# A change to a kernel

A Trainium2 kernel in raw Bass for eight cores. Each change is traced through the code before it is run; then its result is given, and at the end why.

## The inputs

From the reference program:

~~~python
D_MODEL = 1024
BATCH = 8
SEQ = 2048
DEPTH = 4
GRID_W = 64
HEAD_DIM = 64
N_Q_HEADS = 8
N_KV_HEADS = 2
Q_GROUP = N_Q_HEADS // N_KV_HEADS
ATTN_DIM = N_Q_HEADS * HEAD_DIM
KV_DIM = N_KV_HEADS * HEAD_DIM
Q_BLOCK = 128
ROPE_THETA = 10000.0
ROPE_AXIS_DIM = HEAD_DIM // 2
CONV_HEADS = 8
CONV_DIM = CONV_HEADS * HEAD_DIM
IN_DIM = ATTN_DIM + 2 * KV_DIM + 3 * CONV_DIM
MIX_DIM = ATTN_DIM + CONV_DIM
POOL_WINDOWS = (2, 4, 8, 16)
POOL_GROUP = D_MODEL // len(POOL_WINDOWS)
D_FF = 2816
N_EVEN = (DEPTH + 1) // 2
N_ODD = DEPTH // 2
RMS_EPS = 1e-6
kernel_name = "hybrid_attn_shortconv_pool_convffn_encoder"
def setup_inputs(seed: int = 0) -> dict:
    key = jax.random.key(seed)
    ks = jax.random.split(key, 12)
    f32 = jnp.float32
    x = jax.random.normal(ks[0], (BATCH, SEQ, D_MODEL), f32)
    norm_g = 1.0 + 0.05 * jax.random.normal(ks[1], (DEPTH, 4, D_MODEL), f32)
    mix_w_in = jax.random.normal(ks[2], (N_EVEN, D_MODEL, IN_DIM), f32) * D_MODEL ** -0.5
    q_norm_g = 1.0 + 0.05 * jax.random.normal(ks[3], (N_EVEN, HEAD_DIM), f32)
    k_norm_g = 1.0 + 0.05 * jax.random.normal(ks[4], (N_EVEN, HEAD_DIM), f32)
    sconv_w = jax.random.normal(ks[5], (N_EVEN, 3, CONV_DIM), f32) * 3 ** -0.5
    mix_w_out = jax.random.normal(ks[6], (N_EVEN, MIX_DIM, D_MODEL), f32) * MIX_DIM ** -0.5
    pool_w = jax.random.normal(ks[7], (N_ODD, len(POOL_WINDOWS), POOL_GROUP, POOL_GROUP), f32) * POOL_GROUP ** -0.5
    pool_scale = 1.0 + 0.1 * jax.random.normal(ks[8], (N_ODD, D_MODEL), f32)
    ffn_w_up = jax.random.normal(ks[9], (DEPTH, D_MODEL, 2 * D_FF), f32) * D_MODEL ** -0.5
    ffn_conv_w = jax.random.normal(ks[10], (DEPTH, 3, 2 * D_FF), f32) * 3 ** -0.5
    ffn_w_down = jax.random.normal(ks[11], (DEPTH, D_FF, D_MODEL), f32) * D_FF ** -0.5
    return {"x": x, "norm_g": norm_g, "mix_w_in": mix_w_in, "q_norm_g": q_norm_g,
            "k_norm_g": k_norm_g, "sconv_w": sconv_w, "mix_w_out": mix_w_out,
            "pool_w": pool_w, "pool_scale": pool_scale, "ffn_w_up": ffn_w_up,
            "ffn_conv_w": ffn_conv_w, "ffn_w_down": ffn_w_down}
~~~

## The kernel

This version passes the check below. Parts that the changes do not touch are left out, as marked.

~~~python
import itertools
from contextlib import ExitStack
import numpy as np
import concourse.bass as bass
import concourse.mybir as mybir
from concourse.bass_utils import run_bass_kernel_spmd
F32 = mybir.dt.float32
BF16 = mybir.dt.bfloat16
AF = mybir.ActivationFunctionType
ALU = mybir.AluOpType
S = 2048
D = 1024
NCH = 8
DFF = 2816
NFC = 22
DEPTH = 4
EPS = 1e-6
NIN = 18
SB_BASE = 16512
SB_END = 229344
GR = 32
PERM64 = np.array([(d + 16) if (d % 32) < 16 else (d - 16) for d in range(64)])
POOL_W = (2, 4, 8, 16)
TABLE = {AF.Gelu_apprx_tanh: "gelu", AF.Exp: "exp", AF.Ln: "exp"}
class PrmLayout:
    def __init__(self):
        self.n = 0
        self.off = {}
    def add(self, name, ncols):
        self.off[name] = self.n
        self.n += ncols
def make_prm_layout():
    L = PrmLayout()
# ... lines 34 to 52 left out
PL = make_prm_layout()
def fm(vec, nchunk):
    return np.ascontiguousarray(vec.reshape(nchunk, 128).T)
# ... lines 56 to 107 left out
    def cols_for_heads(base, heads):
        return np.concatenate([base + h * 64 + np.arange(64) for h in heads])
# ... lines 110 to 122 left out
def pack_w_out(w):
    return np.ascontiguousarray(w.reshape(8, 128, 8, 128).transpose(2, 1, 0, 3).reshape(8, 128, 1024))
def pack_w_up(w):
    u = w[:, :DFF].reshape(8, 128, NFC, 128)
    g = w[:, DFF:].reshape(8, 128, NFC, 128)
    ug = np.stack([u, g], axis=3)
    return np.ascontiguousarray(ug.transpose(2, 1, 0, 3, 4).reshape(NFC, 128, 2048))
def pack_w_dn(w):
    return np.ascontiguousarray(w.reshape(2, 11, 128, 8, 128).transpose(3, 0, 2, 1, 4).reshape(16, 128, 1408))
def pack_w_pool(w):
    return np.ascontiguousarray(w.reshape(4, 2, 128, 256).transpose(2, 0, 1, 3).reshape(128, 2048))
class View:
    __slots__ = ("ap", "space", "lo", "hi", "p0", "p1")
    def __init__(self, ap, space, lo, hi, p0, p1):
        self.ap, self.space, self.lo, self.hi, self.p0, self.p1 = ap, space, lo, hi, p0, p1
class Buf:
    def __init__(self, t, space, off, ncols, es):
        self.t, self.space, self.off, self.ncols, self.es = t, space, off, ncols, es
    def __call__(self, c0, c1, p0=0, p1=128):
        assert 0 <= c0 < c1 <= self.ncols, (c0, c1, self.ncols)
        return View(self.t[p0:p1, c0:c1], self.space, self.off + c0 * self.es, self.off + c1 * self.es, p0, p1)
class Op:
    __slots__ = ("idx", "eng", "fn", "deps", "edges", "is_dma", "dsem", "dval", "signal", "sigval", "cost", "table", "rank", "begin")
class Heap:
    def __init__(self):
        self.a = []
    def push(self, x):
        a = self.a
        a.append(x)
        i = len(a) - 1
        while i > 0:
            up = (i - 1) >> 1
            if a[up] <= x:
                break
            a[i] = a[up]
            i = up
        a[i] = x
# ... lines 160 to 178 left out
COMPUTE = ("pe", "act", "dve", "pool")
class Prog:
# ... lines 181 to 188 left out
        self.at = {"sb": [[set() for _ in range(nsb)] for _ in range(2)],
                   "ps": [[set() for _ in range(nps)] for _ in range(2)]}
# ... lines 191 to 195 left out
    def alloc(self, ncols, dtype, name=None):
        es = 4 if dtype == F32 else 2
        nbytes = (ncols * es + 31) // 32 * 32
        off = self.sb_top
        self.sb_top += nbytes
        assert self.sb_top <= SB_END, f"SBUF overflow {self.sb_top}"
        self.nbuf += 1
        t = self.nc.alloc_sbuf_tensor_at(f"{name or 'b'}_{self.nbuf}", [128, ncols], dtype, offset=off)
        return Buf(t, "sb", off, ncols, es)
    def alloc_at(self, off, ncols, dtype, name=None):
        es = 4 if dtype == F32 else 2
        self.nbuf += 1
        t = self.nc.alloc_sbuf_tensor_at(f"{name or 'b'}_{self.nbuf}", [128, ncols], dtype, offset=off)
        return Buf(t, "sb", off, ncols, es)
    def meeting(self, space, h, g0, g1):
        out = set()
        for cell in self.at[space][h][g0:g1]:
            out |= cell
        return out
    def note(self, space, h, g0, g1, who):
        key = (g0, g1)
        had = self.rd[space][h].get(key)
        if had is None:
            self.rd[space][h][key] = list(who)
            for g in range(g0, g1):
                self.at[space][h][g].add(key)
        else:
            had.extend(who)
    def add(self, eng, fn, reads=(), writes=(), dma=None, cost=100.0, table=None):
        if self.record:
            op = Op()
# ... lines 227 to 231 left out
        op.idx = len(self.ops)
# ... lines 233 to 239 left out
        op.cost = cost
# ... lines 241 to 247 left out
        def rng(v):
            if v.space == "ps":
                return (v.lo // 2048) * (2048 // GR), ((v.hi + 2047) // 2048) * (2048 // GR)
            return v.lo // GR, (v.hi + GR - 1) // GR
        def halves(v):
            return [h for h in range(2) if (h == 0 and v.p0 < 64) or (h == 1 and v.p1 > 64)]
# ... lines 254 to 287 left out
        deps = []
# ... lines 289 to 300 left out
        op.deps = deps
# ... lines 302 to 327 left out
        def settle(i, only):
            for q in succ[i]:
                near = ops[i].eng == "pe" and ops[q].eng == "pe"
                if near != only:
                    continue
                left[q] -= 1
                if left[q] == 0:
                    ready[ops[q].eng].push((ops[q].rank, q))
# ... lines 336 to 365 left out
    def emit(self):
        nc = self.nc
        with ExitStack() as st:
            esem = {e: st.enter_context(nc.semaphore(f"s_{e}")) for e in COMPUTE}
            dsem = {k: st.enter_context(nc.semaphore(f"d_{k}")) for k in self.dma_counts}
# ... lines 371 to 419 left out
            with nc.Block() as block:
                @block.tensor
                def _(e):
                    run("pe", e)
                @block.scalar
                def _(e):
                    run("act", e)
                @block.vector
                def _(e):
                    run("dve", e)
                @block.gpsimd
                def _(e):
                    run("pool", e)
                @block.sync
                def _(e):
                    run("sp", e)
def width(v):
    n = 1
    for k in v.ap.shape[1:]:
        n *= k
    return n
def act_ns(out, ptrs):
    return 110.0 + 90.0 * ptrs + 0.833 * width(out)
def dve_ns(out, psum):
    return (200.0 if psum else 160.0) + 1.042 * width(out)
def pool_ns(out):
    return 120.0 + 2.33 * width(out)
WMAX = 688
class Sub:
    def __init__(self, parent, base, ncols):
        self.parent, self.base, self.ncols = parent, base, ncols
    def __call__(self, c0, c1, p0=0, p1=128):
        assert 0 <= c0 < c1 <= self.ncols
        return self.parent(self.base + c0, self.base + c1, p0, p1)
class DummyBuf:
    def __call__(self, c0, c1, p0=0, p1=128):
        return View(None, "sb", 0, 0, p0, p1)
class Builder:
    def __init__(self, layers, plan=None):
        self.layers = layers
# ... lines 460 to 463 left out
        P = Prog(nc)
        P.record = plan is None
        self.P = P
        dt = nc.dram_tensor
        self.d_x = dt("xT", [NCH, 128, S], F32, kind="ExternalInput").ap()
# ... lines 469 to 477 left out
        pst = nc.alloc_psum_tensor("ps", [128, 4096], F32)
# ... lines 479 to 485 left out
        self.cst = P.alloc(8, F32, "cst")
# ... lines 487 to 506 left out
        WB = WMAX + 24
# ... lines 508 to 520 left out
    def nxt(self, name, of):
        k = self.turn.get(name, -1) + 1
        self.turn[name] = k
        return of[k % len(of)]
    def unit(self, u, h, off=0):
        ap = self.ps.t[0:128, u * 1024:(u + 1) * 1024].rearrange("p (a c) -> p a c", a=2)[:, :, off:off + h]
        return View(ap, "ps", u * 4096, u * 4096 + 4096, 0, 128)
    def two(self, v):
        return View(v.ap.rearrange("p (a c) -> p a c", a=2), v.space, v.lo, v.hi, v.p0, v.p1)
    def fit(self, u, n, v):
        if n <= 512:
            return self.bank(2 * u, 0, n), v
        return self.unit(u, n // 2), self.two(v)
    def bank(self, b, c0=0, c1=512, p0=0, p1=128):
        return self.ps(b * 512 + c0, b * 512 + c1, p0, p1)
    def pc(self, name, c=0):
        o = PL.off[name] + c
        return self.prm(o, o + 1)
    def xt(self, c, t0, t1):
        return self.xT(c * S + t0, c * S + t1)
    def ht(self, c, t0, t1):
        return self.hT(c * self.HW + t0 + 16, c * self.HW + t1 + 16)
    def dma_key(self, base):
        self.uid += 1
        return f"{base}{self.uid}"
    def mm(self, out, lhsT, rhs, start, stop, cost=None):
        self.P.add("pe", lambda e: e.matmul(out.ap, lhsT.ap, rhs.ap, start=start, stop=stop),
                   reads=[lhsT, rhs], writes=[out],
                   cost=max(60.0, 2.5 + width(out) / 2.4) if cost is None else cost)
    def act(self, out, in_, func, bias=None, scale=1.0):
        reads = [in_]
        kw = {}
        if bias is not None:
            reads.append(bias)
            kw["bias"] = bias.ap
        if isinstance(scale, View):
            reads.append(scale)
            kw["scale"] = scale.ap
        else:
            kw["scale"] = float(scale)
        op = self.P.add("act", lambda e: e.activation(out=out.ap, in_=in_.ap, func=func, **kw),
                   reads=reads, writes=[out], cost=act_ns(out, len(reads) - 1), table=TABLE.get(func))
        op.rank = op.idx + self.P.bias + self.act_bias
    def ew_ns(self, eng, out, ins):
        if eng == "pool":
            return pool_ns(out)
        return dve_ns(out, any(v.space == "ps" for v in ins))
    def tt(self, eng, out, in0, in1, op):
        self.P.add(eng, lambda e: e.tensor_tensor(out=out.ap, in0=in0.ap, in1=in1.ap, op=op),
                   reads=[in0, in1], writes=[out], cost=self.ew_ns(eng, out, (in0, in1)))
    def stt(self, eng, out, in0, scalar, in1, op0, op1):
        reads = [in0, in1]
        if isinstance(scalar, View):
            reads.append(scalar)
            sc = scalar.ap
        else:
            sc = float(scalar)
        self.P.add(eng, lambda e: e.scalar_tensor_tensor(out=out.ap, in0=in0.ap, scalar=sc, in1=in1.ap, op0=op0, op1=op1),
                   reads=reads, writes=[out], cost=self.ew_ns(eng, out, (in0, in1)) + 40.0)
    def ts(self, eng, out, in0, s1, op0, s2=None, op1=None):
        reads = [in0]
        a1 = s1
        if isinstance(s1, View):
            reads.append(s1)
            a1 = s1.ap
        a2 = s2
        if isinstance(s2, View):
            reads.append(s2)
            a2 = s2.ap
        if op1 is None:
            self.P.add(eng, lambda e: e.tensor_scalar(out=out.ap, in0=in0.ap, scalar1=a1, scalar2=None, op0=op0),
                       reads=reads, writes=[out], cost=self.ew_ns(eng, out, (in0,)))
        else:
            self.P.add(eng, lambda e: e.tensor_scalar(out=out.ap, in0=in0.ap, scalar1=a1, scalar2=a2, op0=op0, op1=op1),
                       reads=reads, writes=[out], cost=self.ew_ns(eng, out, (in0,)))
    def recip(self, out, in_):
        self.P.add("dve", lambda e: e.reciprocal(out=out.ap, in_=in_.ap), reads=[in_], writes=[out], cost=100.0 + 6.37 * width(out))
    def memset(self, eng, out, val):
        self.P.add(eng, lambda e: e.memset(out.ap, val), writes=[out])
    def copy(self, eng, out, in_):
        self.P.add(eng, lambda e: e.tensor_copy(out=out.ap, in_=in_.ap), reads=[in_], writes=[out],
                   cost=self.ew_ns(eng, out, (in_,)))
    def shuffle(self, out, in_):
        mask = [(k + 16) % 32 for k in range(32)]
        self.P.add("dve", lambda e: e.stream_shuffle(out=out.ap, in_=in_.ap, mask=mask), reads=[in_], writes=[out],
                   cost=dve_ns(out, False) + 60.0)
    def dma_in(self, queue, out, src_ap, key):
        self.P.add(queue, lambda e: e.dma_start(out=out.ap, in_=src_ap), writes=[out], dma=key,
                   cost=width(out) * 128 * 4 / 180.0)
    def dma_out(self, queue, dst_ap, in_, key):
        return self.P.add(queue, lambda e: e.dma_start(out=dst_ap, in_=in_.ap), reads=[in_], dma=key, cost=width(in_) * 128 * 4 / 180.0)
    WRING_BYTES = 16384
    W_AHEAD = 10
    W_NSEM = 12
    def w_init(self):
        self.wbase = self.P.alloc(self.WRING_BYTES // 2, BF16, "wring")
        self.w_reqs = []
        self.w_next_get = 0
        self.w_next_issue = 0
        self.w_head = 0
        self.w_items = {}
        self.w_bufcache = {}
        self.w_semlast = {}
    def w_get(self, src_fn, ncols):
        if self.plan is None:
            self.w_reqs.append((src_fn, ncols))
            return self.dummy
        i = self.w_next_get
        self.w_next_get += 1
        assert self.plan[i][1] == ncols
        self.w_fill()
        assert i in self.w_items, "weight ring too small for live set"
        return self.w_items[i][2]
    def w_release(self, buf):
        if self.plan is None:
            return
        for k in [k for k in self.w_items if k < self.w_next_get and self.w_items[k][2] is buf]:
            del self.w_items[k]
        self.w_fill()
    def w_fill(self):
        while self.w_next_issue < len(self.plan) and self.w_next_issue < self.w_next_get + self.W_AHEAD:
            j = self.w_next_issue
            src_fn, ncols = self.plan[j]
            size = ncols * 2
            lo = self.w_head
            wrapped = 0
            while wrapped < 2:
                if lo + size > self.WRING_BYTES:
                    lo = 0
                    wrapped += 1
                hit = [b for (a, b, _, _) in self.w_items.values() if lo < b and a < lo + size]
                if not hit:
                    break
                lo = max(hit)
            if wrapped == 2:
                break
            hi = lo + size
            key = (lo, ncols)
            if key not in self.w_bufcache:
                self.w_bufcache[key] = self.P.alloc_at(self.wbase.off + lo, ncols, BF16, "w")
            buf = self.w_bufcache[key]
            semk = f"w{j % self.W_NSEM}"
            op = self.P.add("pool", (lambda sf, b, n: (lambda e: e.dma_start(out=b(0, n).ap, in_=sf())))(src_fn, buf, ncols),
                            writes=[buf(0, ncols)], dma=semk, cost=ncols * 128 * 2 / 130.0)
            prev = self.w_semlast.get(semk)
            if prev is not None and prev.idx not in op.deps:
                op.deps.append(prev.idx)
            self.w_semlast[semk] = op
            self.w_items[j] = (lo, hi, buf, op)
            self.w_head = hi
            self.w_next_issue += 1
    def build(self):
        P = self.P
        self.dma_in("sp", self.prm(0, PL.n), self.d_prm, "prm")
        for tt in range(4):
            for c in range(NCH):
                self.dma_in("sp", self.xt(c, tt * 512, tt * 512 + 512), self.d_x[c][:, tt * 512:tt * 512 + 512], f"x{tt}_{c}")
        self.memset("dve", self.ones(0, 128), 1.0)
        self.memset("dve", self.blk(0, 128), 0.0)
        self.memset("dve", self.blk(0, 64, 0, 64), 1.0)
        self.memset("dve", self.blk(64, 128, 64, 128), 1.0)
        self.memset("dve", self.cst(0, 1), EPS)
        for c in range(NCH):
            self.memset("pool", self.ht(c, -1, 0), 0.0)
            self.memset("pool", self.ht(c, S, S + 1), 0.0)
        for li in self.layers:
            if li % 2 == 0:
                self.attn_mixer(li)
                self.pool_setup(li + 1)
            self.ffn(li)
        self.drain()
        fin = P.add("sp", None)
        fin.deps = [o.idx for o in self.out_ops]
        if self.plan is not None:
            P.emit()
    def pull(self, k):
        while k > 0 and self.side is not None:
            k -= 1
            if next(self.side, 0) == 0:
                self.side = None
    def drain(self):
        while self.side is not None:
            self.pull(64)
    def stat_mm(self, u, sq, n, first, last):
        if n <= 512:
            self.mm(self.bank(2 * u, 0, n), self.ones(0, 128), sq(0, n), first, last)
            return
        h = n // 2
        for a in range(2):
            self.mm(self.bank(2 * u + a, 0, h), self.ones(0, 128), sq(a * h, a * h + h), first, last)
    def rstd(self, u, n, to=None):
        to = u if to is None else to
        a, b = (self.bank(2 * v, 0, n) if n <= 512 else self.unit(v, n // 2) for v in (u, to))
        self.act(a, a, AF.Ln, bias=self.cst(0, 1), scale=1.0 / D)
        self.act(b, a, AF.Exp, scale=-0.5)
    def x_stat(self, u, x0, n):
        for c in range(NCH):
            sq = self.nxt("sq", self.sqr)
            self.act(sq(0, n), self.xt(c, x0, x0 + n), AF.Square)
            self.stat_mm(u, sq, n, c == 0, c == NCH - 1)
            yield 1
    def prenorm(self, gname, x0, n, u=3):
        yield from self.x_stat(u, x0, n)
        self.rstd(u, n)
        yield 1
        for c in range(NCH):
            r, x = self.fit(u, n, self.xt(c, x0, x0 + n))
            _, o = self.fit(u, n, self.ht(c, x0, x0 + n))
            self.stt("dve", o, x, self.pc(gname, c), r, ALU.mult, ALU.mult)
            yield 1
    def evac(self, u, d, n, su, gain, scale=None, last=None):
        sq = self.nxt("sq", self.sqr)
        pv, sv = self.fit(u, n, sq(0, n))
        self.act(sv, pv, AF.Square, scale=1.0 if scale is None else scale)
        pv, ev = self.fit(u, n, self.evs[d](0, n))
        self.act(ev, pv, AF.Copy, scale=gain)
        self.stat_mm(su, sq, n, d == 0, d == NCH - 1)
    def post(self, su, x0, n, store=False):
# ... lines 739 to 741 left out
        for d in range(NCH):
            ev = self.evs[d](0, n)
            xv = self.xt(d, x0, x0 + n)
            r, e2 = self.fit(3, n, ev)
            self.tt("dve", e2, e2, r, ALU.mult)
            yield 1
            self.tt("dve" if store and d % 2 else "pool", xv, xv, ev, ALU.add)
            self.ev_free = d + 1
            yield 1
            if store:
                self.out_ops.append(self.dma_out("sp", self.d_y[d][:, x0:x0 + n], xv, f"y{x0}_{d}"))
    def pool_setup(self, li):
        o = li // 2
        po_, go_ = PL.off[f"psc{o}"], PL.off[f"g{li}_1"]
        self.dma_in("pool", self.wp(0, 2048), self.d_wpool[o], f"wp{o}")
        for gi in range(4):
            self.ts("dve", self.psw(2 * gi, 2 * gi + 2), self.prm(po_ + 2 * gi, po_ + 2 * gi + 2), 1.0 / POOL_W[gi], ALU.mult)
        self.tt("dve", self.pgt(0, 8), self.psw(0, 8), self.prm(go_, go_ + 8), ALU.mult)
    OB = (0, 672, 1360, 2048)
    def pool_part(self, li, k, b0, b1):
# ... lines 762 to 769 left out
        for c in range(NCH):
# ... lines 771 to 773 left out
            A = self.nxt("hs", self.sets)
            def at(buf, a, b):
                return buf(a - o0 + 8, b - o0 + 8)
            if k == 0:
                self.memset("pool", h(0, 8), 0.0)
            else:
                self.copy("pool", h(0, 8 + keep), self.hsave(c * 24, c * 24 + 8 + keep))
            if k == 2:
                self.memset("pool", h(8 + m, 16 + m), 0.0)
            r, x = self.fit(3, n, self.xt(c, b0, b1))
            _, hv = self.fit(3, n, at(h, b0, b1))
            self.stt("dve", hv, x, self.pc(f"g{li}_0", c), r, ALU.mult, ALU.mult)
            yield 1
            if k < 2:
                assert b1 - o1 + 8 <= 24
                self.copy("pool", self.hsave(c * 24, c * 24 + b1 - o1 + 8), at(h, o1 - 8, b1))
            if w == 2:
                self.tt("pool", self.ht(c, o0, o1), at(h, o0 - 1, o1 - 1), at(h, o0, o1), ALU.subtract)
                if k == 0:
                    self.memset("pool", self.ht(c, 0, 1), 0.0)
# ... lines 794 to 820 left out
        def mapped(d):
            gi, dd = d // 2, d % 2
            u = self.nxt("unit", self.ring)
            for a in range(2):
                for cc in range(2):
                    q = (gi * 2 + cc) * 256 + dd * 128
                    self.mm(self.bank(2 * u + a, 0, hm), self.wp(q, q + 128),
                            self.ht(2 * gi + cc, o0 + a * hm, o0 + a * hm + hm), cc == 0, cc == 1)
            return u
        for d in range(NCH):
            u = mapped(d)
            sq = self.nxt("sq", self.sqr)
            pv, sv = self.fit(u, m, sq(0, m))
            self.act(sv, pv, AF.Square, scale=self.psw(d, d + 1))
            self.stat_mm(3, sq, m, d == 0, d == NCH - 1)
            yield 1
        r = self.nxt("hs", self.sets)
        _, rv = self.fit(3, m, r(0, m))
        st = self.unit(3, hm)
        self.act(st, st, AF.Ln, bias=self.cst(0, 1), scale=1.0 / D)
        self.act(rv, st, AF.Exp, scale=-0.5)
        yield 1
        rest = [b for b in self.sets if b is not r]
        for d in range(NCH):
            u = mapped(d)
            v = self.nxt("rest", rest)
            pv, vv = self.fit(u, m, v(0, m))
            self.stt("dve", vv, pv, self.pgt(d, d + 1), rv, ALU.mult, ALU.mult)
            yield 1
            xv = self.xt(d, o0, o1)
            self.tt("pool", xv, xv, v(0, m), ALU.add)
            yield 1
        yield from self.prenorm(f"g{li}_2", o0, m)
    LEAD = 0
    def ffn(self, li):
# ... lines 856 to 858 left out
        heads = (0, 672, 1360, 2048)
        last = li == self.layers[-1]
        def cw(tap, ch):
            return self.prm(fo + tap * 44 + ch, fo + tap * 44 + ch + 1)
        def after(k):
            x0, n = cuts[k], cuts[k + 1] - cuts[k]
            yield from self.post(2, x0, n, store=last)
            if last:
                return
            if odd:
                yield from self.prenorm(f"g{li + 1}_0", heads[k], heads[k + 1] - heads[k])
            else:
                yield from self.pool_part(li + 1, k, cuts[k], cuts[k + 1])
        for k in range(3):
# ... lines 873 to 875 left out
            for c in range(NFC):
                wsl = self.w_get((lambda l_=li, c_=c: self.d_wup[l_, c_]), 2048)
                got = []
                for ug in range(2):
                    u = self.nxt("unit", self.ring)
                    for a in range(2):
                        t0 = x0 + a * h
                        for kc in range(NCH):
                            self.mm(self.bank(2 * u + a, 0, h + 2), wsl(kc * 256 + ug * 128, kc * 256 + ug * 128 + 128),
                                    self.ht(kc, t0 - 1, t0 + h + 1), kc == 0, kc == NCH - 1)
                    self.P.bias = self.LEAD
                    t = self.nxt("ug", self.ugr)
                    t2 = self.two(t(0, n))
                    ch = c + ug * NFC
                    self.act(t2, self.unit(u, h, 1), AF.Copy, scale=cw(1, ch))
                    self.stt("dve", t2, self.unit(u, h, 0), cw(0, ch), t2, ALU.mult, ALU.add)
                    self.stt("dve", t2, self.unit(u, h, 2), cw(2, ch), t2, ALU.mult, ALU.add)
                    got.append(t)
                    self.P.bias = 0
                    self.pull(1 if self.light else 1 + (c % 2 and ug))
                self.w_release(wsl)
                self.P.bias = self.LEAD
                tu, tg = got
                self.act(tg(0, n), tg(0, n), AF.Gelu_apprx_tanh)
                self.tt("pool", self.actb(c * n, c * n + n), tg(0, n), tu(0, n), ALU.mult)
                self.P.bias = 0
            for d in range(NCH):
                u = d % 2
                self.ring = (1 - u,)
                for q in range(2):
                    wsl = self.w_get((lambda l_=li, i_=2 * d + q: self.d_wdn[l_, i_]), 1408)
                    for c in range(11):
                        cc = q * 11 + c
                        for a in range(2):
                            self.mm(self.bank(2 * u + a, 0, h), wsl(c * 128, c * 128 + 128),
                                    self.actb(cc * n + a * h, cc * n + a * h + h), cc == 0, cc == NFC - 1)
                    self.w_release(wsl)
                    self.pull(3)
                while self.side is not None and self.ev_free <= d:
                    self.pull(1)
                self.evac(u, d, n, 2, self.pc(f"g{li}_3", d))
            self.drain()
            self.side = after(k)
            self.ev_free = 0
            self.pull(1)
            self.light = odd
    def attn_mixer(self, li):
        P = self.P
        e = li // 2
        A = self.act_off
        qT = P.alloc_at(A, 4 * S, BF16, "qT")
        kT = P.alloc_at(A + 16384, 2 * S, BF16, "kT")
        ct = P.alloc_at(A + 24576, 512, F32, "cos")
        stb = P.alloc_at(A + 26624, 512, F32, "sin")
        convT = P.alloc_at(self.ev_off, 4 * S, BF16, "convT")
        z = P.alloc_at(self.ev_off + 16416, S + 2, F32, "z")
        z2 = P.alloc_at(self.ev_off + 8192, S + 2, F32, "z")
        wx = [P.alloc_at(A + 4096 * k + 2048, 1024, BF16, "wx") for k in range(3)]
        VW = 16 * 2 * 128
        V = self.ev_off + 24640
        vaug = P.alloc_at(V, VW, BF16, "vaug")
        assert V + 8192 <= SB_END and A + 28672 <= self.ev_off
        offs = [A + 24576, A + 26624, self.tmp_off + 14336] + [self.ev_off + 16416 + 2048 * k for k in range(4)] + [self.wp.off]
        ev0 = [P.alloc_at(v, 512, F32, "ev") for v in offs]
        offs = [A + 16384 + 2048 * k for k in range(4)] + [V + 2048 * k for k in range(4)]
        ev1 = [P.alloc_at(v, 512, F32, "ev") for v in offs]
        small = [P.alloc_at(self.tmp_off + 2048 * k, 512, F32, "tmp") for k in range(8)]
        num, den = small[0], small[1]
        ptbig = [P.alloc_at(self.sq_off + 2048 * k, 1024, BF16, "pt") for k in range(3)]
        sq2 = [P.alloc_at(self.sq_off + 6144 + 1024 * k, 512, BF16, "sq") for k in range(2)]
        so = PL.off[f"scw{e}"]
        tmps = [small[:5]]
        def ntmp():
            return self.nxt("tmp", tmps[0])
        def nsq():
            return self.nxt("sq2", sq2)
        def rsq(bank, scale):
            v = self.bank(bank)
            self.act(v, v, AF.Ln, bias=self.cst(0, 1), scale=scale)
            self.act(v, v, AF.Exp, scale=-0.5)
            return lambda c0, c1, p0=0, p1=128: self.bank(bank, c0, c1, p0, p1)
        fill_banks = [(4, 5)]
        ahead = [True]
        ctmp = [ev0[2], ev0[7]]
        def nb():
            return self.nxt("lead", (0, 1, 2, 3)) if ahead[0] else self.nxt("fill", fill_banks[0])
        def cb():
            return self.nxt("fill", fill_banks[0])
        def ctm():
            return self.nxt("ctmp", ctmp) if ahead[0] else ntmp()
        def mixT(kc, t0, t1):
            if kc < 4:
                return qT(kc * S + t0, kc * S + t1)
            return convT((kc - 4) * S + t0, (kc - 4) * S + t1)
        def win_get(k):
            return self.w_get((lambda e_=e, k_=k: self.d_win[e_, k_]), 1024)
        def proj(bank, wsl, t0, n=512):
            for kc in range(NCH):
                self.mm(self.bank(bank, 0, n), wsl(kc * 128, kc * 128 + 128), self.ht(kc, t0, t0 + n), kc == 0, kc == NCH - 1)
                yield
        oq = PL.off[f"gqrow{e}"]
        ok = PL.off[f"gkrow{e}"]
        self.P.add("dve", lambda en: en.reduce_max(out=self.cst(2, 3).ap, in_=self.prm(oq, oq + 64).ap,
                                                   axis=mybir.AxisListType.X, apply_absolute_value=True),
                   reads=[self.prm(oq, oq + 64)], writes=[self.cst(2, 3)])
        self.P.add("dve", lambda en: en.reduce_max(out=self.cst(3, 4).ap, in_=self.prm(ok, ok + 64).ap,
                                                   axis=mybir.AxisListType.X, apply_absolute_value=True),
                   reads=[self.prm(ok, ok + 64)], writes=[self.cst(3, 4)])
        self.tt("dve", self.cst(1, 2), self.cst(2, 3), self.cst(3, 4), ALU.mult)
        self.ts("dve", self.cst(1, 2), self.cst(1, 2), -8.0, ALU.mult)
        self.memset("pool", vaug(0, VW), 1.0)
        def tables(tt):
            t0 = tt * 512
            self.dma_in("sp", ct(0, 512), self.d_cos[:, t0:t0 + 512], "cos0")
            self.dma_in("sp", stb(0, 512), self.d_sin[:, t0:t0 + 512], "sin0")
        def rope(wsl, tt, gname, j):
            t0 = tt * 512
            b1, b3 = nb(), nb()
            yield from proj(b1, wsl, t0)
            sq = nsq()
            self.act(sq(0, 512), self.bank(b1), AF.Square)
            t1 = ntmp()
            t2 = ntmp()
            if ahead[0]:
                self.act(t1(0, 512), self.bank(b1), AF.Copy, scale=self.pc(gname))
            else:
                self.ts("dve", t1(0, 512), self.bank(b1), self.pc(gname), ALU.mult)
            self.mm(self.bank(b3), self.blk(0, 128), sq(0, 512), True, True)
            yield
            r = rsq(b3, 1.0 / 64)
            self.shuffle(t2(0, 512), t1(0, 512))
            self.stt("dve", t1(0, 512), self.bank(b1), self.pc(gname), ct(0, 512), ALU.mult, ALU.mult)
            self.tt("pool", t2(0, 512), t2(0, 512), stb(0, 512), ALU.mult)
            self.tt("pool", t1(0, 512), t1(0, 512), t2(0, 512), ALU.add)
            if j is not None:
                self.tt("dve", qT(j * S + t0, j * S + t0 + 512), t1(0, 512), r(0, 512), ALU.mult)
                return
            for g in range(2):
                for oh in range(2):
                    self.tt("dve", kT(g * S + t0, g * S + t0 + 512, oh * 64, oh * 64 + 64),
                            t1(0, 512, g * 64, g * 64 + 64), r(0, 512, g * 64, g * 64 + 64), ALU.mult)
        def values(wv, tk):
            b = nb()
            for kc in range(NCH):
                self.mm(self.bank(b, 0, 128), self.ht(kc, tk * 128, tk * 128 + 128),
                        wv(kc * 128, kc * 128 + 128), kc == 0, kc == NCH - 1)
            for g in range(2):
                o = (tk * 2 + g) * 128
                self.act(vaug(o, o + 64), self.bank(b, g * 64, g * 64 + 64), AF.Copy)
        def queries(tt, load=True):
            if load:
                tables(tt)
            for j in range(4):
                wm = win_get(j)
                yield from rope(wm, tt, f"gq{e}", j)
                self.w_release(wm)
        def conv_in(zz, tt, wgc, wci):
            t0 = tt * 512
            b1, b2 = cb(), cb()
            yield from proj(b1, wgc, t0)
            g = ctm()
            if ahead[0]:
                self.act(g(0, 512), self.bank(b1), AF.Copy)
            else:
                self.copy("dve", g(0, 512), self.bank(b1))
            yield from proj(b2, wci, t0)
            self.tt("dve", zz(1 + t0, 1 + t0 + 512), self.bank(b2), g(0, 512), ALU.mult)
        def conv_out(c, zz, tt, wgb):
            t0 = tt * 512
            b3 = cb()
            yield from proj(b3, wgb, t0)
            t = ctm()
            if ahead[0]:
                self.act(t(0, 512), zz(1 + t0, 1 + t0 + 512), AF.Copy, scale=self.prm(so + 4 + c, so + 4 + c + 1))
            else:
                self.ts("dve", t(0, 512), zz(1 + t0, 1 + t0 + 512), self.prm(so + 4 + c, so + 4 + c + 1), ALU.mult)
            self.stt("dve", t(0, 512), zz(t0, t0 + 512), self.prm(so + c, so + c + 1), t(0, 512), ALU.mult, ALU.add)
            self.stt("dve", t(0, 512), zz(t0 + 2, t0 + 514), self.prm(so + 8 + c, so + 8 + c + 1), t(0, 512), ALU.mult, ALU.add)
            self.tt("dve", convT(c * S + t0, c * S + t0 + 512), self.bank(b3), t(0, 512), ALU.mult)
        def conv(c):
            wgc = win_get(5 + c)
            wci = win_get(9 + c)
            wgb = win_get(13 + c)
            for tt in range(4):
                yield from conv_in(z, tt, wgc, wci)
            for tt in range(4):
                yield from conv_out(c, z, tt, wgb)
            for w in (wgc, wci, wgb):
                self.w_release(w)
        def wout_get(d):
            return self.w_get((lambda e_=e, d_=d: self.d_wout[e_, d_]), 1024)
        def mixed(b, wsl, t0, part, first, last):
            for kc in part:
                self.mm(self.bank(b), wsl(kc * 128, kc * 128 + 128), mixT(kc, t0, t0 + 512),
                        first and kc == part[0], last and kc == part[-1])
                yield
        EARLY = (4, 5, 6, 7, 0, 1, 2)
        def out_shadow(tt, ev):
            t0 = tt * 512
            pend = None
            for d in range(NCH):
# ... lines 1077 to 1080 left out
                evv = ev[d](0, 512)
                self.copy("dve", evv, self.bank(6))
                self.tt("pool", sq(0, 512), evv, evv, ALU.mult)
                if pend is not None:
                    self.mm(self.bank(7), self.ones(0, 128), pend(0, 512), d == 1, False)
                    yield
                pend = sq
            self.mm(self.bank(7), self.ones(0, 128), pend(0, 512), False, True)
            yield
        def settle(tt, ev, sbank, gained):
# ... lines 1091 to 1093 left out
            for d in range(NCH):
                evv = ev[d](0, 512)
                xv = self.xt(d, t0, t0 + 512)
                if gained:
                    self.tt("dve", evv, evv, r(0, 512), ALU.mult)
                    self.ev_free = d + 1
                else:
                    self.stt("dve", evv, evv, self.pc(f"g{li}_1", d), r(0, 512), ALU.mult, ALU.mult)
                self.tt("pool", xv, xv, evv, ALU.add)
                yield 1
        def norm_shadow(tt):
            t0 = tt * 512
            for c in range(NCH):
                sq = nsq()
                xv = self.xt(c, t0, t0 + 512)
                self.tt("pool", sq(0, 512), xv, xv, ALU.mult)
                self.mm(self.bank(7), self.ones(0, 128), sq(0, 512), c == 0, c == NCH - 1)
                yield
            r = rsq(7, 1.0 / D)
            for c in range(NCH):
                self.stt("dve", self.ht(c, t0, t0 + 512), self.xt(c, t0, t0 + 512),
                         self.pc(f"g{li}_2", c), r(0, 512), ALU.mult, ALU.mult)
        def out_last(ev):
            t0 = 3 * 512
            def finish(d, b):
                sq = self.nxt("sq", self.sqr)
                evv = ev[d](0, 512)
                self.act(sq(0, 512), self.bank(b), AF.Square)
                self.act(evv, self.bank(b), AF.Copy, scale=self.pc(f"g{li}_1", d))
                self.mm(self.bank(6), self.ones(0, 128), sq(0, 512), d == 0, d == NCH - 1)
            held = []
            for d in range(4):
                held.append(wout_get(d))
                drain(mixed(d, held[d], t0, EARLY, True, False))
            for d in range(4):
# ... lines 1129 to 1137 left out
        def closing(ev):
            yield from settle(3, ev, 6, True)
            yield from self.prenorm(f"g{li}_2", 2 * 512, 512)
            yield from self.prenorm(f"g{li}_2", 3 * 512, 512)
        def drain(it):
            for _ in it:
                pass
        heads = {}
        def conv_head(upto):
            if not heads:
                for zz in (z, z2):
                    self.memset("pool", zz(0, 1), 0.0)
                    self.memset("pool", zz(S + 1, S + 2), 0.0)
                heads["w"] = [[win_get(5), win_get(9), win_get(13)], wx]
                for k, q in enumerate((6, 10, 14)):
                    self.dma_in("pool", wx[k](0, 1024), self.d_win[e, q], f"wx{li}_{k}")
                heads["n"] = 0
            P.bias = 1000
            while heads["n"] <= upto:
                tt = heads["n"]
                for c in range(2):
                    zz, w = (z, z2)[c], heads["w"][c]
                    drain(conv_in(zz, tt, w[0], w[1]))
                    if tt > 0:
                        drain(conv_out(c, zz, tt - 1, w[2]))
                    if tt == 3:
                        drain(conv_out(c, zz, 3, w[2]))
                heads["n"] += 1
            P.bias = 0
            if upto == 3:
                for w in heads["w"][0]:
                    self.w_release(w)
        for tt in range(4):
            if li == self.layers[0]:
                drain(self.prenorm(f"g{li}_0", tt * 512, 512, u=3))
            elif tt == 2:
                self.drain()
                conv_head(1)
            wk = win_get(4)
            tables(tt)
            for _ in rope(wk, tt, f"gk{e}", None):
                self.pull(1)
            self.w_release(wk)
            wv = win_get(17)
            for tk in range(tt * 4, tt * 4 + 4):
                values(wv, tk)
                self.pull(2)
            self.w_release(wv)
            if tt < 2:
                for _ in queries(tt, False):
                    self.pull(1)
            if li == self.layers[0] or tt >= 2:
                conv_head(tt)
        ahead[0] = False
        fill_banks[0] = (6, 7)
        tmps[0] = small[2:7]
        have = [0]
        def rest():
            have[0] = 1
            yield from conv(2)
            yield from queries(2)
            have[0] = 2
            yield from conv(3)
            yield from queries(3)
            have[0] = 3
        def outs():
            for tt in range(3):
                while landed[0] < tt + 1:
                    yield
                yield from out_shadow(tt, ev0)
                if tt < 2:
                    yield from settle(tt, ev0, 7, False)
                    yield from norm_shadow(tt)
        landed = [0]
        fill = itertools.chain(rest(), outs())
        steps = [(j, qt, kc) for qt in range(4) for j in range(4) for kc in range(16)]
        RATE = 2.1
        credit = [0.0]
        self.act_bias = -8000
        def qk_step(i):
            j, qt, kc = steps[i]
            g = j // 2
            sb0 = (i % 2) * 2
            for hh in range(2):
                p0, p1 = hh * 64, hh * 64 + 64
                self.mm(self.bank(sb0 + hh), kT(g * S + kc * 128, g * S + kc * 128 + 128, p0, p1),
                        qT(j * S + qt * 512, j * S + qt * 512 + 512, p0, p1), True, True,
                        cost=90.0 if hh == 0 else 315.0)
            pt = ptbig[i % 3]
            P.bias += 8000
            self.act(pt(0, 1024), self.ps(sb0 * 512, sb0 * 512 + 1024), AF.Exp, bias=self.cst(1, 2), scale=0.125)
            P.bias -= 8000
        def pv_step(i):
            j, qt, kc = steps[i]
            g = j // 2
            pt = ptbig[i % 3]
            for hh in range(2):
                self.mm(self.bank(4 + hh), vaug((kc * 2 + g) * 128, (kc * 2 + g) * 128 + 128),
                        pt(hh * 512, hh * 512 + 512), kc == 0, kc == 15, cost=227.0)
            if kc == 15:
                for hh in range(2):
                    self.copy("dve", den(0, 512, hh * 64, hh * 64 + 64), self.bank(4 + hh, 0, 512, 64, 128))
                    self.copy("dve", num(0, 512, hh * 64, hh * 64 + 64), self.bank(4 + hh, 0, 512, 0, 64))
                self.recip(den(0, 512), den(0, 512))
                self.tt("dve", qT(j * S + qt * 512, j * S + qt * 512 + 512), num(0, 512), den(0, 512), ALU.mult)
                if j == 3:
                    landed[0] = qt + 1
        for i in range(len(steps) + 1):
            if i < len(steps):
                j, qt, kc = steps[i]
                if j == 0 and kc == 0:
                    while have[0] < qt:
                        next(fill)
                P.bias = -4000
                qk_step(i)
                P.bias = 0
# ... lines 1254 to 1269 left out
_CACHE = {}
def get_builder(layers):
    key = tuple(layers)
    if key not in _CACHE:
        rec = Builder(list(layers), plan=None)
        _CACHE[key] = Builder(list(layers), plan=rec.w_reqs)
    return _CACHE[key]
def prep_shared(norm_g, mix_w_in, q_norm_g, k_norm_g, sconv_w, mix_w_out, pool_w, pool_scale,
# ... lines 1278 to 1288 left out
    }
def run_layers(xT_all, shared, layers):
    b = get_builder(layers)
    in_maps = []
    for core in range(8):
        m = dict(shared)
        m["xT"] = np.ascontiguousarray(xT_all[core])
        in_maps.append(m)
    res = run_bass_kernel_spmd(b.nc, in_maps, core_ids=list(range(8)))
    return np.stack([r["yT"] for r in res.results])
LAUNCH_GROUPS = [[0, 1, 2, 3]]
def kernel(x, norm_g, mix_w_in, q_norm_g, k_norm_g, sconv_w, mix_w_out, pool_w, pool_scale,
           ffn_w_up, ffn_conv_w, ffn_w_down):
    f = lambda a: np.asarray(a, dtype=np.float32)
    x = f(x)
    shared = prep_shared(f(norm_g), f(mix_w_in), f(q_norm_g), f(k_norm_g), f(sconv_w), f(mix_w_out),
                         f(pool_w), f(pool_scale), f(ffn_w_up), f(ffn_conv_w), f(ffn_w_down))
    xT = np.ascontiguousarray(x.transpose(0, 2, 1).reshape(8, NCH, 128, S))
    for grp in LAUNCH_GROUPS:
        xT = run_layers(xT, shared, grp)
    out = xT.reshape(8, D, S).transpose(0, 2, 1)
    return np.ascontiguousarray(out).astype(np.float32)
~~~

## The check

Each version is built for the chip and then run in the instruction-level simulator with its race detector on. The run must end, and the outputs must be finite and agree with the reference within bounds. A version can fail by a data race, a semaphore race, a deadlock, NaN or inf, wrong values, a read of memory that it has not written, or a refusal by the build. The simulator fills memory that was never written with NaN and refuses most reads of bytes that still belong to an earlier tile.

## Change 1, to the kernel above

~~~diff
--- before.py
+++ after.py
@@ -605,8 +605,8 @@
         self.P.add("dve", lambda e: e.stream_shuffle(out=out.ap, in_=in_.ap, mask=mask), reads=[in_], writes=[out],
                    cost=dve_ns(out, False) + 60.0)
     def dma_in(self, queue, out, src_ap, key):
-        self.P.add(queue, lambda e: e.dma_start(out=out.ap, in_=src_ap), writes=[out], dma=key,
-                   cost=width(out) * 128 * 4 / 180.0)
+        return self.P.add(queue, lambda e: e.dma_start(out=out.ap, in_=src_ap), writes=[out], dma=key,
+                          cost=width(out) * 128 * 4 / 180.0)
     def dma_out(self, queue, dst_ap, in_, key):
         return self.P.add(queue, lambda e: e.dma_start(out=dst_ap, in_=in_.ap), reads=[in_], dma=key, cost=width(in_) * 128 * 4 / 180.0)
     WRING_BYTES = 16384
@@ -662,6 +662,8 @@
             semk = f"w{j % self.W_NSEM}"
             op = self.P.add("pool", (lambda sf, b, n: (lambda e: e.dma_start(out=b(0, n).ap, in_=sf())))(src_fn, buf, ncols),
                             writes=[buf(0, ncols)], dma=semk, cost=ncols * 128 * 2 / 130.0)
+            if 2 <= j < 8:
+                op.deps.append(self.first_x[j].idx)
             prev = self.w_semlast.get(semk)
             if prev is not None and prev.idx not in op.deps:
                 op.deps.append(prev.idx)
@@ -671,10 +673,10 @@
             self.w_next_issue += 1
     def build(self):
         P = self.P
+        self.first_x = []
+        for c in range(NCH):
+            self.x_load(0, c)
         self.dma_in("sp", self.prm(0, PL.n), self.d_prm, "prm")
-        for tt in range(4):
-            for c in range(NCH):
-                self.dma_in("sp", self.xt(c, tt * 512, tt * 512 + 512), self.d_x[c][:, tt * 512:tt * 512 + 512], f"x{tt}_{c}")
         self.memset("dve", self.ones(0, 128), 1.0)
         self.memset("dve", self.blk(0, 128), 0.0)
         self.memset("dve", self.blk(0, 64, 0, 64), 1.0)
@@ -693,6 +695,9 @@
         fin.deps = [o.idx for o in self.out_ops]
         if self.plan is not None:
             P.emit()
+    def x_load(self, tt, c):
+        op = self.dma_in("sp", self.xt(c, tt * 512, tt * 512 + 512), self.d_x[c][:, tt * 512:tt * 512 + 512], f"x{tt}_{c}")
+        self.first_x.append(op)
     def pull(self, k):
         while k > 0 and self.side is not None:
             k -= 1
@@ -914,6 +919,8 @@
                 while self.side is not None and self.ev_free <= d:
                     self.pull(1)
                 self.evac(u, d, n, 2, self.pc(f"g{li}_3", d))
+                if last and k == 2 and d == 5:
+                    self.act(self.cst(4, 5), self.cst(0, 1), AF.Exp)
             self.drain()
             self.side = after(k)
             self.ev_free = 0
@@ -1010,10 +1017,10 @@
             if j is not None:
                 self.tt("dve", qT(j * S + t0, j * S + t0 + 512), t1(0, 512), r(0, 512), ALU.mult)
                 return
+            self.tt("dve", kT(t0, t0 + 512), t1(0, 512), r(0, 512), ALU.mult)
             for g in range(2):
-                for oh in range(2):
-                    self.tt("dve", kT(g * S + t0, g * S + t0 + 512, oh * 64, oh * 64 + 64),
-                            t1(0, 512, g * 64, g * 64 + 64), r(0, 512, g * 64, g * 64 + 64), ALU.mult)
+                self.copy("pool", kT(S + t0, S + t0 + 512, (1 - g) * 64, (1 - g) * 64 + 64),
+                          kT(t0, t0 + 512, g * 64, g * 64 + 64))
         def values(wv, tk):
             b = nb()
             for kc in range(NCH):
@@ -1167,6 +1174,11 @@
             if upto == 3:
                 for w in heads["w"][0]:
                     self.w_release(w)
+        if li == self.layers[0]:
+            tables(0)
+            for tt in range(1, 4):
+                for c in range(NCH):
+                    self.x_load(tt, c)
         for tt in range(4):
             if li == self.layers[0]:
                 drain(self.prenorm(f"g{li}_0", tt * 512, 512, u=3))
@@ -1174,7 +1186,8 @@
                 self.drain()
                 conv_head(1)
             wk = win_get(4)
-            tables(tt)
+            if tt > 0 or li > self.layers[0]:
+                tables(tt)
             for _ in rope(wk, tt, f"gk{e}", None):
                 self.pull(1)
             self.w_release(wk)
@@ -1220,7 +1233,8 @@
             sb0 = (i % 2) * 2
             for hh in range(2):
                 p0, p1 = hh * 64, hh * 64 + 64
-                self.mm(self.bank(sb0 + hh), kT(g * S + kc * 128, g * S + kc * 128 + 128, p0, p1),
+                o = S if hh != g else 0
+                self.mm(self.bank(sb0 + hh), kT(o + kc * 128, o + kc * 128 + 128, p0, p1),
                         qT(j * S + qt * 512, j * S + qt * 512 + 512, p0, p1), True, True,
                         cost=90.0 if hh == 0 else 315.0)
             pt = ptbig[i % 3]
~~~

### Trace

1. The hunks in order.
- `dma_in` now returns its op.
- `w_fill`: weight DMAs j = 2..7 gain a dependency on `first_x[j]`.
- `build`: only the tt = 0 loads of x are issued, ahead of `prm`. `x_load` is new and keeps the keys `x{tt}_{c}`.
- `ffn`: one extra ScalarE Exp, `cst(0, 1)` into `cst(4, 5)`, at last layer, k = 2, d = 5.
- `rope`, key branch: one VectorE multiply into `kT(t0, t0 + 512)` on 128 partitions, then two GpSimd copies into `kT(S + t0, ...)` with the partition halves exchanged.
- `attn_mixer`: in the first layer `tables(0)` and the x loads for tt = 1..3 come before the loop, and `tables(0)` is skipped inside it.
- `qk_step`: the kT column base becomes `o = S if hh != g else 0`.

2. Does `first_x[j]` exist when `w_fill` reads it? `build` appends eight ops (tt = 0, c = 0..7) before any `w_get`. The first `w_get` is `win_get(4)` in the tt loop, after 24 more appends, so the list holds 32. Indices 2..7 are the tt = 0 loads. In the recording pass `w_get` returns the dummy and never reaches `w_fill`. The constructor of `Prog` and the body of `add` are partly left out; `dma_out` and `w_fill` already use the return value of `add` as an op with `idx` and `deps`.

3. Can the new edges close a cycle or repeat? The x loads on `sp` read only DRAM, write fresh `xt` bytes and are the first ops added, so they wait on nothing. Each edge points from a later index to index j, that is 2..7. The weight op writes the ring, the x load writes `xT`, so the tracker has not already listed that edge. Each x load owns its key, for example `x0_2`, whose semaphore gets one increment of 16. The Trainium skill, "DMA: Bandwidth & Descriptors", states that only the full 16 means landed and that a shared semaphore misleads with two DMAs in flight; with one DMA per key the wait is unambiguous. The `prev` chain on `w{j % 12}` is unchanged. How `emit` turns `deps` into waits is left out.

4. Is every x tile loaded, in program order, before its first reader? tt = 0 is read by `prenorm(g0_0, 0, 512)` after `build` added the loads. For tt = 1, 2, 3 the loads are added before `for tt in range(4)`, which holds the first reads, `xt(c, 512, 1024)` up to `xt(c, 1536, 2048)`. The ops added ahead of them in `attn_mixer` (two `reduce_max`, the `cst` arithmetic, the `vaug` memset, `tables(0)`) touch no x. All 32 keys appear once, because the branch fires only for `li == self.layers[0]`, and layer 0 is even. No wait disappears with the moved block: the edges come from `writes=[out]`.

5. Tables. Layer 0: `tables(0)` once before the loop; tt = 0 gives `0 > 0 or 0 > 0`, false, so no second load; tt = 1..3 load as before. Layer 2: `2 > 0` is true, all four load. The count on `cos0` and `sin0` is the same as before. Between the early load and the first reader in `rope` stands only `prenorm`, which uses `sqr`, unit 3 and `ht`. `ct` lies at A + 24576 and `ev0[0]` aliases it, but `ev0` is written only in `out_shadow`, far later. Each later `tables` overwrites `ct` after readers of the previous contents, which orders successive DMAs on the key.

6. The extra Exp. It reads `cst(0, 1)`, set to EPS by the memset in `build`, and writes column 4 of an 8-column buffer. Printed lines use columns 0..3 only. The result exp(1e-6) is finite and unread. All 32 bytes of `cst` fall in one GR cell, so the write gains edges to earlier readers and later readers of `cst(0, 1)` wait on it; all point backwards in program order. Its ScalarE neighbours are the `evac` Square and Copy, filler functions of every table set. Nothing is disturbed.

7. The new kT layout. `t1` holds KV head 0 on partitions 0..63 and head 1 on 64..127; `r` is the per-head factor on the same partitions. Block 0 (columns 0..2047): lower half head 0, upper half head 1. Copy g = 0 writes block S, partitions 64..127, from block 0, partitions 0..63: head 0. Copy g = 1 writes block S, partitions 0..63: head 1. For tt = 0 the columns are 2048..2559, for tt = 3 they are 3584..4095, within `2 * S` = 4096.

8. The readers, by case. j = 0, 1 (g = 0): hh = 0 takes o = 0, lower, head 0; hh = 1 takes o = S, upper, head 0. j = 2, 3 (g = 1): hh = 0 takes o = S, lower, head 1; hh = 1 takes o = 0, upper, head 1. Every case reads head g, as the old `g * S` blocks gave. kc = 15 with o = S ends at 2048 + 2048 = 4096. All four quarters are written for all tt before the step loop starts. Rounding is equal: one bf16 rounding in the multiply, then an exact bf16 copy.

9. Ordering of those accesses. The multiply writes both halves of bytes A + 16384 + 2·t0 onward; each copy lists that view in `reads`, so it follows the multiply. The two copies write the same byte range on different halves (`p0 < 64`, `p1 > 64`), so they are disjoint in partitions and neither reads what the other writes. The matmuls list kT in `reads`. In layer 2 kT aliases `actb` and `ev1`; the multiply and the copies both declare `writes`, covering the same bytes as the old four multiplies.

10. Are the operands legal? The multiply has one SBUF input and one PSUM input, all starting at partition 0, the same form as the qT line. The copies are SBUF to SBUF in bf16, so GpSimd touches no PSUM. The open question is the partition shift: input at 0 and output at 64, and the reverse. The Trainium skill, "GPSIMD Engine Reference", states that core k owns partitions 16k..16k+15 for ordinary compute; whether a copy may start input and output in different quadrants, the Trainium skill does not say. What the lines show: both operands span 64 partitions, start at 0 or 64, and take partitions from dim 0 with unit row step. No printed GpSimd op shifts partitions, so this stays a residual risk of refusal, without a rule that it breaks.

11. Weighing. Indices, load order, table count and the head mapping each closed on a printed line. No fault is certain. The riskiest new access is the partition-shifting GpSimd copy into `kT(S + t0, ...)`: its order is closed by `reads=[in_], writes=[out]` in `copy`, its content by `o = S if hh != g else 0`, and its legality is only likely. Second is the handling of the added DMA edges in the unseen `emit`. The forecast is a pass.

Verdict before the run: it passes the check (chance of passing: 77 in 100).

### Result

The version failed with a data race.

~~~text
RaceCondition: Serialization hazard (Pool instruction with Q7 core 0 reading SBUF partitions 64-79 then Pool instruction with Q7 core 4 reading SBUF partitions 64-79): the earlier instruction is Pool instruction #42 and engine Pool is only synchronized with Pool instructions through #39 when the current instruction issues; two Q7 cores both reading, or both writing, the same 16 SBUF partitions at the same time can corrupt data and hang the Pool engine (seen on trn2 hardware). Make the Pool engine wait for the earlier instruction's completion before it issues the current one.
Earlier instruction:
I-25051 :  PL TensorCopy out=[dt.bfloat16@kT_36_78_set+2048:[[4096, 64], [1, 512]]] in=[dt.bfloat16@kT_36_78_set+262144:[[4096, 64], [1, 512]]] 
Current instruction:
I-25054 :  PL TensorTensor wait:S[s_dve]>=23 out=[dt.float32@tmp_65_107_set:[[512, 128], [1, 512]]] in=[dt.float32@tmp_65_107_set:[[512, 128], [1, 512]], dt.float32@sin_38_80_set:[[512, 128], [1, 512]]] op=AluOpType.mult  update:S[s_pool]++1
~~~

## Trying a fix

Both named operations are on Pool. A kT row has 4096 elements, so `kT+262144` is partition 64, column 0, and `kT+2048` is partition 0, column 2048: the g = 1 copy at tt = 0. Q7 cores count from the operand's start partition, so core 0 reads partitions 64-79. The later operation is `rope`'s 128-partition multiply of `t2` by `stb`; there core 4 reads 64-79. Pool has waited only through #39, not #42, and the operands share no bytes, so the tracker gives no edge. The change's line `self.copy("pool", kT(...` set it off; its g = 0 copy has the same slip, with core 0 writing 64-79. Both halves must leave Pool. VectorE already made such shifted writes in the old multiplies; to keep the copies on Pool, a wait or an explicit drain on Pool would be needed between them and a later 128-partition operation such as this multiply of `t2` by `stb`.

~~~diff
--- before.py
+++ after.py
@@ -1020,5 +1020,5 @@
             self.tt("dve", kT(t0, t0 + 512), t1(0, 512), r(0, 512), ALU.mult)
             for g in range(2):
-                self.copy("pool", kT(S + t0, S + t0 + 512, (1 - g) * 64, (1 - g) * 64 + 64),
+                self.copy("dve", kT(S + t0, S + t0 + 512, (1 - g) * 64, (1 - g) * 64 + 64),
                           kT(t0, t0 + 512, g * 64, g * 64 + 64))
         def values(wv, tk):
~~~

VectorE has no Q7 cores, and the other printed Pool compute operations span all 128 partitions, so this hazard should vanish. `reads` and `writes` stay declared, so the copy waits for the multiply, likely by the same left-out path that orders `recip`. No buffer or DMA count changes. The remaining risk is a second fault hidden behind the first, perhaps in the added DMA edges; a pass is more likely. Chance of passing: 88 in 100.

The patched version passed the check.

The run confirms that the hazard is gone once both copies are on VectorE, and the added DMA edges pass too; the patched version was not run on a chip. This cures the fault. It gives up GpSimd's share of the kT work, but keeps the single multiply and the new layout. "Both halves must leave Pool" is too strong: completion waits around each copy would also do, as the same text allows.

## Why change 1 failed

The rule comes from the message: two Q7 cores must not both read, or both write, the same 16 partitions at once, and program order on Pool does not prevent it. Before the change, every printed Pool compute operand started at partition 0, so each core met only its own partitions. The message reports corruption and hangs on trn2; this kernel on a chip is not run.

The trace in hindsight. Step 10 reached the line and asked only about legality: "a residual risk of refusal, without a rule that it breaks". The build accepted the copy. The step cited core ownership of partitions 16k..16k+15 and noted that no printed GpSimd op shifts partitions. It skipped the same page's warning that cores run ahead into the next Pool instruction. Its fixed map is false for these copies: core k handles start+16k to start+16k+15, and 16k to 16k+15 is only the case of start 0.

Step 9 assumed that declared byte overlap is the only hazard, and step 11 called the order "closed by `reads=[in_], writes=[out]`". No step listed the Pool neighbours of the copies, such as the 128-partition Pool ops on `t1`, `t2` and `stb` in the next `rope`, which have no dependency on `kT`.

Step 5 is wrong that `ev0` "is written only in `out_shadow`": `ctmp = [ev0[2], ev0[7]]` and `settle` write it too, harmlessly here. It is also wrong that "only `prenorm`" stands between the early `tables(0)` and `rope`: the 24 x loads and the weight loads of `win_get(4)` stand there too, on views other than `ct` and `stb`. The second risk named, the `first_x[j]` edges, stands in the patched version, which passed.

To carry over. When a GpSimd instruction's input or output starts on a partition other than 0, list the Pool instructions around it and check for a completion wait or an explicit drain against each one in which a different Q7 core, counted from that operand's own start partition, also reads (for an input) or also writes (for an output) the same partitions, even in unrelated buffers. A tracker keyed on byte overlap adds no such wait.
